# A change to a kernel

A Trainium2 kernel in raw Bass. Each change is traced through the code before it is run; then its result is given, and at the end why.

## The inputs

From the reference program:

~~~python
D_MODEL = 1024
BATCH = 1
SEQ = 256
DEPTH = 2
GRID_W = 64
CTX_LEN = 256
POS_BASE = 10000.0
LN_EPS = 1e-6
SSM_HEADS = 24
SSM_HEAD_DIM = 64
D_INNER = SSM_HEADS * SSM_HEAD_DIM
SSM_GROUPS = 4
HEADS_PER_GROUP = SSM_HEADS // SSM_GROUPS
SSM_STATE = 128
CONV_W = 5
CONV_CH = D_INNER + 2 * SSM_GROUPS * SSM_STATE
CHUNK = 128
FOURIER_GROUPS = 4
FOURIER_GROUP_DIM = 256
FOURIER_W = FOURIER_GROUPS * FOURIER_GROUP_DIM
N_BRANCH = 2
OFF_XBC = D_INNER
OFF_DT = OFF_XBC + CONV_CH
OFF_FOUR = OFF_DT + 2 * SSM_HEADS
OFF_GATE = OFF_FOUR + FOURIER_W
N_IN = OFF_GATE + N_BRANCH * D_MODEL
N_EXPERTS = 64
TOP_K = 8
N_EXPERT_GROUPS = 8
TOPK_GROUPS = 4
EXPERT_FF = 256
SHARED_FF = 256
ROUTE_SCALE = 2.5
MOE_BLOCK = 128
DEEPNORM_ALPHA = (2 * DEPTH) ** 0.25
DEEPNORM_BETA = (8 * DEPTH) ** -0.25
kernel_name = 'hybrid_ssd_fourier_moe_diffusion_block'
~~~

The reference program's inputs, by name, type and shape:

~~~text
x: float32 [1, 256, 1024]
c: float32 [1, 1024]
ctx: float32 [1, 256, 1024]
c_ctx: float32 [1024]
w_ada: float32 [2, 1024, 6144]
b_ada: float32 [2, 6144]
w_in: float32 [2, 1024, 7216]
conv_w: float32 [2, 5, 2560]
conv_b: float32 [2, 2560]
dt_bias: float32 [2, 2, 24]
a_log: float32 [2, 2, 24]
d_skip: float32 [2, 24]
ssm_norm_w: float32 [2, 1536]
w_br_ssm: float32 [2, 1536, 1024]
w_br_four: float32 [2, 1024, 1024]
w_out: float32 [2, 1024, 1024]
ln1_g: float32 [2, 1024]
ln1_b: float32 [2, 1024]
ln2_g: float32 [2, 1024]
ln2_b: float32 [2, 1024]
router_w: float32 [2, 1024, 64]
router_bias: float32 [2, 64]
w1: float32 [2, 64, 1024, 256]
w3: float32 [2, 64, 1024, 256]
w2: float32 [2, 64, 256, 1024]
ws1: float32 [2, 1024, 256]
ws3: float32 [2, 1024, 256]
ws2: float32 [2, 256, 1024]
~~~

## The kernel

This version passes the check below. Parts that the changes do not touch are left out, as marked.

~~~python
import concourse.bass as bass
from concourse import mybir
import numpy as np
from contextlib import ExitStack
F32 = mybir.dt.float32
I32 = mybir.dt.int32
ACT = mybir.ActivationFunctionType
ALU = mybir.AluOpType
AX = mybir.AxisListType
P = 128
D = 1024
KD = D // P
SEQ = 256
NT = SEQ // P
# ... lines 15 to 29 left out
NE, FF, TOPK, NGRP, TOPG = 64, 256, 8, 8, 4
# ... lines 31 to 42 left out
C_ID, C_LE, C_GE, C_LT, C_ONE = 0, 128, 256, 384, 512
# ... lines 44 to 83 left out
    pos = np.concatenate([np.broadcast_to(er[:, None], (rows, grid_w, D // 2)),
                          np.broadcast_to(ec[None], (rows, grid_w, D // 2))], -1)
    return pack, dft, np.ascontiguousarray(pos.reshape(SEQ, D).astype(np.float32))
CALLS = [(0, 1, True), (0, 0, True), (1, 1, False), (1, 0, True)]
TILES = {0: [0, 1], 1: [2, 3]}
MOE_TILES = {0: [2, 3, 0, 1], 1: [0, 1]}
ADA_W = 512
ADA_WIDE = 4
ADA_LATE = 16
NEXT_RING = 3
# ... lines 94 to 99 stand in the diff
        return None
    n = {"four": j, "xbc": 4 + j, "z": 14 + j}.get(kind, ADA_LATE)
    return n if n < ADA_LATE else None
def slabs_of(m, full):
    main = []
    if full:
        main += [("four", j) for j in range(4)]
    main += [("dt", 0)]
    main += [("xbc", j) for j in range(10 if full else 8)]
    if full:
        main += [("z", j) for j in range(6)]
# ... lines 111 to 116 left out
    if full:
# ... lines 118 to 124 left out
SLABS = [(m, kind, j) for m, (_, _, full) in enumerate(CALLS) for kind, j in slabs_of(m, full)]
# ... lines 126 to 136 left out
class Stage:
    def __init__(self, sem, counts):
        self.sem, self.counts = sem, counts
    def at(self, m, k):
        assert 0 < k <= self.counts[m]
        return sum(self.counts[:m]) + k
    def all(self, m):
        return sum(self.counts[:m + 1])
def hybrid_block_kernel(nc, ins, consts, dfts, grid, out, scratch):
    ctx = ExitStack()
    with ctx:
# ... lines 148 to 151 left out
        def stage(name, full, part=0):
            return Stage(sem(name), [full if f else part for _, _, f in CALLS])
        xres = sb("xres", [P, 4, D])
        cst = sb("cst", [P, NC_COLS])
        ident, tri_le, tri_ge, tri_lt, ones = (cst[:, o:o + P] for o in (C_ID, C_LE, C_GE, C_LT, C_ONE))
# ... lines 157 to 173 left out
        def carve(n, at=None):
# ... lines 175 to 180 left out
        uT = carve(KD * SEQ).rearrange("p (k t) -> p k t", k=KD)
# ... lines 182 to 208 left out
        uT_of, mT_of, lnx_of = [uT, uT, uT, mT], [mT, mT, mT, uT], [lnx, lnx, lnx, zs_row]
# ... lines 210 to 212 left out
        dtv = carve(NT * 48).rearrange("p (c n) -> p c n", c=NT)
        adt = carve(NT * 48).rearrange("p (c n) -> p c n", c=NT)
        acu = carve(NT * 96).rearrange("p (c n) -> p c n", c=NT)
        eac = carve(NT * 48).rearrange("p (c n) -> p c n", c=NT)
        dec = carve(NT * 48).rearrange("p (c n) -> p c n", c=NT)
        ecd = carve(NT * 48).rearrange("p (c n) -> p c n", c=NT)
        sp = [carve(NT * 48).rearrange("p (c n) -> p c n", c=NT) for _ in range(4)]
# ... lines 220 to 280 left out
        psum = ctx.enter_context(nc.psum_tensor("psum", [P, 8, 512], F32))
        bank = [psum[:, i, :] for i in range(8)]
# ... lines 283 to 305 left out
        t_uT = stage("u_ready", 2, 2)
        t_acc = stage("conv_first_tap", 10, 8)
        t_cv = stage("conv_done", 10, 8)
        t_cs = stage("conv_silu", 10, 8)
        t_ctp = stage("conv_transposed", 8, 8)
        t_xs = stage("conv_token_major", 8, 8)
        t_ex = stage("dt_halves_copied_then_exp_then_cumulated_exp_then_inverse_dt", 4, 3)
        t_dt = stage("dt_raw_scaled_cumulated_decay", 4, 4)
        t_acp = stage("dt_folded_then_cumulated_product", 2, 2)
        t_w = Stage(sem("weighted_x_ready"), [16 if c[1] else 8 for c in CALLS])
        t_stp = Stage(sem("state_product"), [16 if c[1] else 8 for c in CALLS])
        t_st = Stage(sem("state_ready"), [16 if c[1] else 8 for c in CALLS])
# ... lines 318 to 377 left out
        def _(sp):
# ... lines 379 to 411 left out
            def slab(m, kind, j):
# ... lines 413 to 426 left out
                c0, cn = {"four": (OFF_FOUR, SW), "xbc": (OFF_XBC, SW), "z": (0, SW), "dt": (OFF_DT, HALF),
# ... lines 428 to 452 left out
            def rows_after(m, kind, j):
                if (kind, j) == ("z", 3):
                    store_heads(m)
                if (kind, j) in SSD_SLABS:
                    q = SSD_SLABS.index((kind, j))
# ... lines 458 to 471 left out
            for l in range(DEPTH):
# ... lines 473 to 481 left out
                for m, (cl, _, full) in enumerate(CALLS):
                    if cl == l:
                        for n_, (kind, j) in enumerate(slabs_of(m, full)):
                            slab(m, kind, j)
                            if full:
                                rows_after(m, kind, j)
                            if m == 0 and n_ == NSLOT - 1:
                                streams()
                            if full and n_ == 3 * NSLOT:
# ... lines 491 to 573 left out
        def _(pe):
            mm = nc.tensor.matmul
            tp = nc.tensor.transpose
            pe.wait_ge(s_const, 16)
            def sum_result(lc, i):
# ... lines 579 to 582 left out
                for j in range(ON_PE[lc][i]):
                    if j % 2 == 0:
                        pe.wait_ge(e_yin[j // 2], 16 * (i + 1 + (nt0 if lc else 0)))
                    for half in range(2):
                        last = mm(bank[banks[half]], diag[i][:, j, :], yall[i % 2][:, j, half * 512:(half + 1) * 512],
                                  start=j == 0, stop=j == ON_PE[lc][i] - 1)
                last.then_inc(e_sum, 1)
            for l in range(DEPTH):
                pe.wait_ge(s_csil, 2)
                def fourth_products(o, w, j, n):
                    lo = 2 * (ADA_LATE - 1 - j)
                    for k in range(KD):
                        q = 32 * (k % 4)
                        i_ = mm(o[q:q + 32, :], csil[:, k, lo:lo + 32], w[:, k, :], start=j == 0 and k < 4, stop=j == n - 1 and k >= 4,
                                skip_group_check=True)
                    return i_
                def fold(o, part, n, w):
                    for c in range(n):
                        i_ = mm(o[:, w * c:w * (c + 1)], part[:, c * P:(c + 1) * P], fold4[:, 0:w], start=True, stop=True)
# ... lines 602 to 616 left out
                            params_transposed()
                    wide_fold(bank[2], 0, EARLY_SUM)
                else:
                    sum_result(0, 0)
                    params_transposed()
                    sum_result(0, 1)
                def heads_product(m):
                    for c in range(NT):
                        mm(bank[2][0:32, c * P:(c + 1) * P], adt[:, c, 0:32], tri_le, start=True, stop=True)
# ... lines 626 to 638 stand in the diff
                        mm(bank[5 + 2 * (i % 2)][:, 0:GW], btok[:, c, g * STATE:(g + 1) * STATE], wst[:, i % 2, :],
                           start=True, stop=True).then_inc(t_stp.sem, 1)
                def u_transposes(m, t):
                    pe.wait_ge(t_lnx.sem, t_lnx.at(m, t + 1))
                    for k in range(KD):
                        last = tp(psum[:, 3 + 2 * t + k // 4, (k % 4) * P:(k % 4 + 1) * P], lnx_of[m][:, t, k * P:(k + 1) * P], ident)
                    last.then_inc(t_utp.sem, 1)
                def u2_transposes(i):
                    pe.wait_ge(s["u2_normed"], of(l, "u2_normed", i + 1))
# ... lines 648 to 652 left out
                for m, (cl, stream, full) in enumerate(CALLS):
                    if cl != l:
                        continue
                    uT, mT = uT_of[m], mT_of[m]
                    if m not in (AHEAD, BETWEEN):
                        for t in range(NT):
                            u_transposes(m, t)
                            if m == AHEAD - 1:
                                sum_result(0, 2 + t)
                    pe.wait_ge(t_uT.sem, t_uT.at(m, 2))
# ... lines 663 to 670 left out
                    def channel_major(kind, j, rhs, ks, between=None):
                        w, o = begin(kind, j)
                        for a in range(2):
                            for k in range(ks):
                                last = mm(o[:, a, :], w[:, k, a * P:(a + 1) * P], rhs[:, k, :],
                                          start=k == 0, stop=k == ks - 1, skip_group_check=True)
                                if (a, k) == (1, ks - 1):
                                    last.then_inc(s_slab, 1)
                                if between:
                                    between(a * ks + k + 1)
                    def token_major(kind, j, lhs, cols, between=None):
                        w, o = begin(kind, j)
                        for a in range(NT):
                            for k in range(KD):
                                last = mm(o[:, a, 0:cols], lhs[:, k, a * P:(a + 1) * P], w[:, k, 0:cols], start=k == 0, stop=k == KD - 1,
# ... lines 686 to 688 left out
                                if between:
                                    between(a * KD + k + 1)
                    def out_half(a, pair, unit):
                        b = BANK_NO[(m, "wo", unit)]
                        who, cnt = freed(b - 2)
                        pe.wait_ge(s_read[who], cnt)
                        for q, j in enumerate(pair):
                            n = SLAB_NO[(m, "wo", j)]
                            pe.wait_ge(s_slab_in[n % NSLOT], 16 * (n // NSLOT + 1))
                            for k in range(KD):
                                last = mm(bank[b % 2][:, q * SW:(q + 1) * SW], mT[:, k, a * P:(a + 1) * P], ring[n % NSLOT][:, k, :],
                                          start=k == 0, stop=k == KD - 1, skip_group_check=True)
                            if a == NT - 1:
# ... lines 702 to 708 stand in the diff
                        o = bank[2 + 5 * (j % 2)]
                        for a in range(2):
                            ch = 2 * j + a
                            src = cxt[:, (2 * j + a) % 4, :] if ch < XT_TILES else bT[:, ch - XT_TILES, :]
# ... lines 713 to 718 stand in the diff
                    def late_ada(kind, j):
                        n = ada_after(m, kind, j)
                        if n is None:
                            return
                        no = SLAB_NO[(m, "ada", n)]
                        pe.wait_ge(s_slab_in[no % NSLOT], 16 * (no // NSLOT + 1))
                        fourth_products(bank[3][:, 0:SW], ring[no % NSLOT], n, ADA_LATE).then_inc(s_slab, 1)
# ... lines 726 to 733 stand in the diff
                        pe.wait_ge(e_comb[0], 5)
                    def dt_halves():
                        w, _ = begin("dt", 0)
                        o = bank[BANK_NO[(m, "dt", 0)] % 2]
                        for k in range(KD // 2):
                            for h in range(2):
                                last = mm(o[h * HALF:(h + 1) * HALF, 0:SEQ], w[:, h * (KD // 2) + k, 0:HALF], uT[:, h * (KD // 2) + k, :],
                                          start=k == 0, stop=k == KD // 2 - 1, skip_group_check=True)
                        last.then_inc(s_slab, 1)
                    def dt_fold(done):
                        if done == 4:
                            pe.wait_ge(t_ex.sem, t_ex.at(m, 1))
                            o = bank[BANK_NO[(m, "dt", 0)] % 2]
                            for c in range(NT):
# ... lines 748 to 773 stand in the diff
                            pe.wait_ge(t_sm.sem, t_sm.at(m, it))
                        else:
                            pe.wait_ge(t_ctc.sem, t_ctc.at(m, 1))
                            pe.wait_ge(t_cs.sem, t_cs.at(m, 10))
                        mm(bank[2][:, 2 * P:3 * P], bT[:, g, c * P:(c + 1) * P], cT[:, g, c * P:(c + 1) * P], start=True, stop=True).then_inc(t_sc.sem, 1)
                    if full:
# ... lines 780 to 789 stand in the diff
                        def feature_dft(g):
                            if g >= 2:
                                pe.wait_ge(t_f1c.sem, t_f1c.at(m, g - 1))
                            for t in range(NT):
                                o = bank[3 + 2 * (g % 2) + t][:, 0:2 * FH]
                                for k in range(2):
                                    last = mm(o, fT[:, 2 * g + k, t * P:(t + 1) * P], dft[:, 0, k, :], start=k == 0, stop=k == 1)
                            last.then_inc(t_f1.sem, 1)
                        def token_dft(g):
# ... lines 799 to 802 left out
                            for a in range(2):
                                for at, n, src, c0 in ((a * FH, FH, a, 0), (2 * FH + a * TH, TH, FH + a, FH)):
                                    for t in range(NT):
                                        last = mm(o[:, at:at + n], fA[:, g % 2, t, src:src + P], dft[:, 1, t, c0:c0 + n], start=t == 0, stop=t == 1)
# ... lines 807 to 810 left out
                        pe.wait_ge(t_st.sem, t_st.all(m))
# ... lines 812 to 817 left out
                    if full:
                        def y_products(it):
# ... lines 820 to 823 left out
                            else:
                                pe.wait_ge(t_st.sem, t_st.all(m))
                            for r in range(HPG):
                                h = g * HPG + r
                                last = mm(bank[5][:, r * HD:(r + 1) * HD], seg[it % 2][0][:, r, :], xs[:, c, h * HD:(h + 1) * HD],
                                          start=True, stop=True)
                            for d in range(2):
                                which = c if d == 0 else 1 - c
                                if stream == 0 or which == 1:
                                    last = mm(bank[6 + d][:, 0:GW], cT[:, g, c * P:(c + 1) * P],
# ... lines 834 to 836 left out
                        pe.wait_ge(t_xs.sem, t_xs.at(m, 8))
                        for it in range(8):
                            j = it // 2
                            w, o = begin("g2" if it % 2 == 0 else "bf", j)
                            rhs = uT if it % 2 == 0 else fO
                            for a in range(2):
                                for k in range(KD):
                                    last = mm(o[:, a, :], w[:, k, a * P:(a + 1) * P], rhs[:, k, :], start=k == 0, stop=k == KD - 1, skip_group_check=True)
# ... lines 845 to 849 left out
                    if full:
                        for j in range(4):
                            channel_major("g1", j, uT, KD)
# ... lines 853 to 863 left out
                        for j in range(4):
                            w, o = begin("bsa", j)
                            w2, _ = begin("bsb", j)
                            for a in range(2):
                                for k in range(6):
                                    last = mm(o[:, a, :], w[:, k, a * P:(a + 1) * P], ynT[:, k, :], start=k == 0, stop=False)
                                if a == 1:
                                    last.then_inc(s_slab, 1)
                                for k in range(6):
                                    last = mm(o[:, a, :], w2[:, k, a * P:(a + 1) * P], ynT[:, 6 + k, :], start=False, stop=k == 5)
                            last.then_inc(s_slab, 1)
                        for k in range(KD):
                            pe.wait_ge(t_gd.sem, t_gd.at(m, k + 1))
                            last = mm(psum[:, 3 + k // 4, (k % 4) * P:(k % 4 + 1) * P], ones, lnx[:, 0, k * P:(k + 1) * P], start=True, stop=True)
# ... lines 878 to 889 left out
                def logits(i):
# ... lines 891 to 895 left out
                    for k in range(KD):
                        pe.wait_ge(s["u2_ready"], of(l, "u2_ready", KD * i + k + 1))
                        last = mm(bank[2][:, 0:NE], u2T[:, k, i * P:(i + 1) * P], rw[:, k, :], start=k == 0, stop=k == KD - 1)
# ... lines 899 to 902 left out
                def up(o, lhs, w, between=None):
                    for k in range(KD):
                        if k == KD // 2 and between:
                            between()
                        last = mm(o.rearrange("p (a n) -> p a n", a=2), lhs(k), w[:, k, :, :], start=k == 0, stop=k == KD - 1)
# ... lines 908 to 912 left out
                def down(src, w):
                    for half in range(2):
                        for k in range(2):
                            last = mm(bank[5 + half][:, :], src[:, k, :], w[:, k, half * 512:(half + 1) * 512], start=k == 0, stop=k == 1)
                    return last
                def shared_up(i, between=None):
# ... lines 919 to 923 left out
                    up(bank[i % 2], lambda k: u2T[:, k, i * P:(i + 1) * P], w13[2], between).then_inc(s["shared_up"], 1)
# ... lines 925 to 937 left out
                def g2_rows(v):
# ... lines 939 to 942 left out
                    for k in range(KD):
                        pe.wait_ge(s["g2_diag"], of(l, "g2_diag", v * KD + k + 1))
                        last = mm(psum[:, k // 4, (k % 4) * P:(k % 4 + 1) * P], ones, gdiag[v][:, k * P:(k + 1) * P], start=True, stop=True)
                    last.then_inc(s["g2_rows"], 1)
                def count_tokens():
                    pe.wait_ge(s["routed"], of(l, "routed", nt // 2))
                    for c in range(nt):
                        for b in range(c):
                            mm(bank[7][:, c * NE:(c + 1) * NE], ones, msk[:, b, :], start=b == 0, stop=False)
                        mm(bank[7][:, c * NE:(c + 1) * NE], tri_lt, msk[:, c, :], start=c == 0, stop=True)
                    for b in range(nt):
                        last = mm(bank[7][:, 4 * NE:5 * NE], ones, msk[:, b, :], start=b == 0, stop=b == nt - 1)
# ... lines 955 to 958 left out
                def slot_table():
                    for i in range(nt):
                        pe.wait_ge(s["onehots"], of(l, "onehots", 2 * i + 2))
                        for j in range(TOPK):
                            c = slice(j % 2 * HALF, (j % 2 + 1) * HALF)
                            last = mm(bank[7][c, 0:P], onec[i][:, j, :], onep[i][:, j, :], start=i == 0 and j < 2, stop=i == nt - 1 and j >= 6)
                    last.then_inc(s["plan_products"], 1)
                    pe.wait_ge(s["table_copied"], of(l, "table_copied", 1))
                    mm(bank[7][:, 2 * P:2 * P + HALF], tabT, cst[:, C_FOLD:C_FOLD + HALF], start=True, stop=True).then_inc(s["plan_products"], 1)
# ... lines 968 to 1021 left out
                def pair_up(i, rounds, between=None):
# ... lines 1023 to 1027 left out
                    for k in range(KD):
                        if k == KD // 2 and between:
                            between()
                        for b in range(2):
                            c = slice(b * HALF, (b + 1) * HALF)
                            last = mm(bank[0][c, :].rearrange("p (a n) -> p a n", a=2), xTe[0][:, k, c], w13[b][:, k, :, :],
                                      start=k == 0, stop=k == KD - 1)
                    last.then_inc(z["up"], 1)
                def alone_up(i, rounds, between):
# ... lines 1037 to 1040 left out
                    up(bank[1], lambda k: xTe[1][:, k, :], w13[2], between).then_inc(z["up"], 1)
# ... lines 1042 to 1049 left out
                def pair_down(i, rounds):
# ... lines 1051 to 1053 left out
                    for half in range(2):
                        for k in range(2):
                            for b in range(2):
                                c = slice(b * HALF, (b + 1) * HALF)
                                last = mm(bank[5 + half][c, :], hT[0][:, k, c], w2s[b][:, k, half * 512:(half + 1) * 512],
# ... lines 1059 to 1093 left out
        def _(act):
            a_ = nc.scalar.activation
            count = {"chain": 0, "ln": 0}
            def link(ins_):
                count["chain"] += 1
                ins_.then_inc(s_achain, 1)
                act.wait_ge(s_achain, count["chain"])
# ... lines 1101 to 1105 left out
            for l in range(DEPTH):
# ... lines 1107 to 1111 left out
                link(a_(aneg[:, :], hpar[:, 48:96], ACT.Exp))
# ... lines 1113 to 1115 left out
                for m, (cl, stream, full) in enumerate(CALLS):
                    if cl != l:
                        continue
                    def u_copies(m, t):
# ... lines 1120 to 1124 left out
                        last.then_inc(t_uT.sem, 1)
                    act.wait_ge(s_modc, 2 * l + 1)
                    if m != AHEAD:
# ... lines 1128 to 1133 left out
                    def conv_silu(j):
                        act.wait_ge(t_cv.sem, t_cv.at(m, j + 1))
                        if j < 6 and j >= 2:
                            act.wait_ge(t_ctp.sem, t_ctp.at(m, j - 1))
                        for a in range(2):
                            ch = 2 * j + a
                            if ch < XT_TILES:
                                dst = cxt[:, ch % 4, :]
                            elif ch < XT_TILES + GROUPS:
                                dst = bT[:, ch - XT_TILES, :]
                            else:
                                dst = cT[:, ch - XT_TILES - GROUPS, :]
                            last = a_(dst, cacc[:, ch % 4, :], ACT.Silu)
                        last.then_inc(t_cs.sem, 1)
                    def conv_out(j):
                        act.wait_ge(t_ctp.sem, t_ctp.at(m, j + 1))
                        src = bank[2 + 5 * (j % 2)].rearrange("p (c n) -> p c n", c=NT)
                        dst = xs[:, :, j * SW:(j + 1) * SW] if j < 6 else btok[:, :, (j - 6) * SW:(j - 5) * SW]
                        a_(dst, src, ACT.Copy).then_inc(t_xs.sem, 1)
                    def late_copy(kind, j):
                        if ada_after(m, kind, j) != ADA_LATE - 1:
                            return
                        act.wait_ge(s_slab, SLAB_NO[(m, "ada", ADA_LATE - 1)] + 1)
                        a_(late_part, bank[3][:, 0:SW], ACT.Copy).then_inc(s_ada_row, 1)
                    if full:
                        for j in range(4):
                            src = product("four", j)
                            a_(fT[:, 2 * j:2 * j + 2, :], src.rearrange("p (a t) -> p a t", a=2), ACT.Copy).then_inc(s_read["act"], 1)
                            late_copy("four", j)
# ... lines 1163 to 1168 stand in the diff
                        if j >= 2:
                            act.wait_ge(t_cs.sem, t_cs.at(m, j - 1))
                        for a in range(2):
                            ch = 2 * j + a
                            last = a_(cacc[:, ch % 4, :], src[:, a * SEQ:(a + 1) * SEQ], ACT.Identity,
                                      scale=par[:, 60 + 2 * 20 + ch:61 + 2 * 20 + ch], bias=par[:, 160 + ch:161 + ch])
                        last.then_inc(t_acc.sem, 1)
                        late_copy("xbc", j)
                        if j >= 1:
# ... lines 1178 to 1194 stand in the diff
                        a_(sp[2], sp[1], ACT.Exp, scale=-1.0).then_inc(t_ex.sem, 1)
                        for j in range(6):
                            src = product("z", j)
                            a_(zs[:, :, j * SW:(j + 1) * SW], src.rearrange("p (c n) -> p c n", c=NT), ACT.Silu).then_inc(s_read["act"], 1)
                            if j == 0:
                                act.wait_ge(t_ctm.sem, t_ctm.at(m, 1))
                                a_(cumT[0:HALF, :, :], bank[2][0:HALF, 0:NT * P].rearrange("p (c l) -> p c l", c=NT), ACT.Copy).then_inc(t_ctc.sem, 1)
                            late_copy("z", j)
                        for g in range(GROUPS):
# ... lines 1204 to 1209 left out
                        def decay(it):
# ... lines 1211 to 1213 left out
                            for r in range(HPG):
                                i_ = a_(f[:, r, :], f[:, r, :], ACT.Relu, scale=-1.0, bias=acu[:, c, h0 + r:h0 + r + 1])
                            link(i_)
                            act.wait_ge(t_seg.sem, t_seg.at(m, it + 1))
                            a_(v, v, ACT.Exp).then_inc(t_exp.sem, 1)
                            for r in range(HPG):
                                i_ = a_(f[:, r, :], f[:, r, :], ACT.Exp, scale=-1.0, bias=log_dt[:, c, h0 + r:h0 + r + 1])
# ... lines 1221 to 1348 left out
        def _(dve):
            V = nc.vector
            count = {"chain": 0, "ln": 0}
            def link(ins_):
                count["chain"] += 1
                ins_.then_inc(s_chain, 1)
                dve.wait_ge(s_chain, count["chain"])
# ... lines 1356 to 1368 left out
            def norm(dst, src, last=None):
                statistics(src)
                inverse_root(mv[:, 1:2], 1.0)
                i_ = V.tensor_scalar(dst, src, mv[:, 0:1], rsq[:, 3:4], ALU.subtract, ALU.mult)
# ... lines 1373 to 1376 left out
            def post_norm(t, tmp, which):
                statistics(tmp)
                dve.wait_ge(s_lnrow, 32 * (which + 1))
                link(V.scalar_tensor_tensor(tmp, tmp, mv[:, 0:1], lnrow[:, 0, :], ALU.subtract, ALU.mult))
                inverse_root(mv[:, 1:2], 1.0)
                return V.scalar_tensor_tensor(xres[:, t, :], tmp, rsq[:, 3:4], lnrow[:, 1, :], ALU.mult, ALU.add)
            def modulate(lo, hi, src, wide_by):
                n = (hi - lo) // wide_by
                for c in range(wide_by):
                    last = V.tensor_tensor(modc[:, lo + c:hi:wide_by, :], src[:, 2 * n * c:2 * n * (c + 1)].rearrange("p (j v) -> p j v", v=2),
                                           par[:, lo + c:hi:wide_by].unsqueeze(2).to_broadcast([P, n, 2]), ALU.add)
                link(last)
                plain = [o for o in (8, 32) if lo <= o < hi]
# ... lines 1390 to 1414 left out
            def add_results(l, i):
                t, done = MOE_TILES[l][i], i + 1 + (nt0 if l else 0)
# ... lines 1417 to 1419 left out
                dve.wait_ge(e_yin[k // 2], 16 * done)
                dve.wait_ge(e_yin[TOPK // 2 - 1], 16 * done)
# ... lines 1422 to 1425 left out
                dve.wait_ge(e_sum, done)
# ... lines 1427 to 1445 left out
            for l in range(DEPTH):
# ... lines 1447 to 1456 left out
                for m, (cl, stream, full) in enumerate(CALLS):
# ... lines 1458 to 1464 left out
                    dve.wait_ge(t_acp.sem, t_acp.at(m, 1))
# ... lines 1466 to 1469 left out
                    V.scalar_tensor_tensor(sp[0], sp[2], -1.0, sp[2], ALU.mult, ALU.max).then_inc(t_dt.sem, 1)
                    dve.wait_ge(t_ex.sem, t_ex.at(m, 2))
                    link(V.tensor_scalar(sp[3], sp[1], 2.0, None, ALU.add))
                    link(V.reciprocal(sp[3], sp[3]))
                    link(V.tensor_tensor(sp[1], sp[1], sp[3], ALU.mult))
                    link(V.tensor_tensor(sp[3], sp[1], sp[1], ALU.mult))
                    link(V.tensor_scalar(sp[0], sp[3], 2.0 / 17, None, ALU.mult))
                    for d_ in (15, 13, 11, 9, 7, 5, 3):
                        link(V.scalar_tensor_tensor(sp[0], sp[0], 2.0 / d_, sp[3], ALU.add, ALU.mult))
                    link(V.scalar_tensor_tensor(sp[0], sp[0], 2.0, sp[1], ALU.add, ALU.mult))
# ... lines 1480 to 1486 stand in the diff
                            sh = tap - CONVW // 2
                            lo, hi = max(0, -sh), min(SEQ, SEQ - sh)
                            for a in range(2):
                                ch = 2 * j + a
                                dst = cacc[:, ch % 4, lo:hi]
                                i_ = V.scalar_tensor_tensor(dst, src[:, a * SEQ + lo + sh:a * SEQ + hi + sh],
                                                            par[:, 60 + tap * 20 + ch:61 + tap * 20 + ch], dst, ALU.mult, ALU.add)
                                if tap == 4 and a == 1:
                                    i_.then_inc(t_cv.sem, 1)
                                    dve.wait_ge(t_cv.sem, t_cv.at(m, j + 1))
# ... lines 1497 to 1513 stand in the diff
                        if i >= 2:
                            dve.wait_ge(t_stp.sem, t_stp.at(m, i - 1))
                        h0 = d * HEADS + g * HPG
                        V.tensor_tensor(wst[:, i % 2, :].rearrange("p (h d) -> p h d", h=HPG),
                                        xs[:, c, g * GW:(g + 1) * GW].rearrange("p (h d) -> p h d", h=HPG),
                                        dec[:, c, h0:h0 + HPG].unsqueeze(2).to_broadcast([P, HPG, HD]), ALU.mult).then_inc(t_w.sem, 1)
                    def state_add(i, d, c, g, dst, prev):
                        dve.wait_ge(t_stp.sem, t_stp.at(m, i + 1))
                        h0 = d * HEADS + g * HPG
                        src = bank[5 + 2 * (i % 2)][:, 0:GW].rearrange("p (h d) -> p h d", h=HPG)
                        hsl = slice(g * HPG, (g + 1) * HPG)
                        if prev is None:
                            V.tensor_copy(dst[:, hsl, :], src).then_inc(t_st.sem, 1)
                        else:
                            link(V.tensor_tensor(dst[:, hsl, :], prev[:, hsl, :],
                                                 ecd[:, c, h0:h0 + HPG].unsqueeze(2).to_broadcast([P, HPG, HD]), ALU.mult))
                            V.tensor_tensor(dst[:, hsl, :], dst[:, hsl, :], src, ALU.add).then_inc(t_st.sem, 1)
# ... lines 1531 to 1547 left out
                    if full:
                        dsk = hpar[:, 96:120]
                        log_dt, from_row = sp[0], sp[1]
                        dve.wait_ge(t_ex.sem, t_ex.at(m, 4))
# ... lines 1552 to 1554 left out
                        link(V.tensor_tensor(from_row, acu[:, :, 0:48], log_dt, ALU.subtract))
                        def head(it):
# ... lines 1557 to 1559 left out
                            for r in range(HPG):
                                h = HEADS + g * HPG + r
                                i_ = V.tensor_scalar(v[:, r, :], v[:, r, :], from_row[:, c, h:h + 1], log_dt[:, c, h:h + 1], ALU.subtract, ALU.min)
# ... lines 1563 to 1565 left out
                            V.tensor_tensor(sm[:, 0, :], src, tri_le, ALU.mult)
                            V.tensor_tensor(sm[:, 1, :], src, tri_ge, ALU.mult).then_inc(t_sm.sem, 1)
                        def weigh(it):
                            dve.wait_ge(t_exp.sem, t_exp.at(m, 2 * it + 1))
                            dve.wait_ge(t_sm.sem, t_sm.at(m, it + 1))
                            f, v = seg[it % 2]
                            sm = smask[it % 2]
                            link(V.tensor_tensor(v, v, sm[:, 1, :].unsqueeze(1).to_broadcast([P, HPG, P]), ALU.mult))
                            dve.wait_ge(t_exp.sem, t_exp.at(m, 2 * it + 2))
                            link(V.tensor_tensor(f, f, sm[:, 0, :].unsqueeze(1).to_broadcast([P, HPG, P]), ALU.mult))
                            V.tensor_tensor(f, f, v, ALU.add).then_inc(t_lm.sem, 1)
# ... lines 1577 to 1582 left out
                        def tail(it):
# ... lines 1584 to 1591 left out
                            for d in range(2):
                                w_ = c if d == 0 else 1 - c
                                if stream == 0 or w_ == 1:
                                    h0 = d * HEADS + g * HPG
                                    link(V.tensor_tensor(v3(y1), v3(bank[6 + d][:, 0:GW]), hb(eac[:, c, h0:h0 + HPG]), ALU.mult))
# ... lines 1597 to 1603 left out
                        def unfold(g):
# ... lines 1605 to 1611 left out
                            for a in range(2):
                                f_ = fO[:, 2 * g + a, :]
                                V.tensor_tensor(f_[:, 1:P], cos_[:, a, 1:P], half[:, a, :], ALU.add if a else ALU.subtract)
                                last = V.tensor_tensor(f_[:, SEQ - 1:P:-1], cos_[:, a, 1:P], half[:, a, :], ALU.subtract if a else ALU.add)
                            last.then_inc(t_f2c.sem, 1)
                        unfold(0)
                        unfold(1)
                        head(0)
                        unfold(2)
                        unfold(3)
                        weigh(0)
# ... lines 1623 to 1631 stand in the diff
                        dve.wait_ge(t_h.sem, t_h.at(m, 2))
                        for c in range(NT):
                            dve.wait_ge(t_ss.sem, t_ss.at(m, c + 1))
                            inverse_root(rss[:, c, 0:1], 1.0 / DIN)
                            V.tensor_scalar(zs[:, c, :], zs[:, c, :], rsq[:, 3:4], None, ALU.mult).then_inc(t_yn.sem, 1)
                        for k in range(KD):
                            V.tensor_scalar(lnx[:, 0, k * P:(k + 1) * P], ident, modc[:, 16 + k, stream:stream + 1], None, ALU.mult).then_inc(t_gd.sem, 1)
                        for j in range(4):
                            dve.wait_ge(s_slab, SLAB_NO[(m, "bsb", j)] + 1)
                            dve.wait_ge(s_read["act"], freed(BANK_NO[(m, "g1", j)])[1])
# ... lines 1642 to 1722 left out
                full, halves = fcum[:, NE - 1:NE], hcum[:, NE - 1:NE]
                def plan_steps():
# ... lines 1725 to 1730 left out
                    link(V.tensor_tensor(nhalf, nhalf, nfull, ALU.subtract))
                    link(V.tensor_tensor_scan(fcum, ones[:, 0:NE], nfull, 0.0, ALU.mult, ALU.add))
                    link(V.tensor_tensor_scan(hcum, ones[:, 0:NE], nhalf, 0.0, ALU.mult, ALU.add))
                    link(V.tensor_tensor(t0, full, halves, ALU.add))
                    link(V.tensor_tensor(t1, t0, full, ALU.add))
# ... lines 1736 to 1740 left out
                    link(V.tensor_scalar(extra, full, steps, 0.0, ALU.subtract, ALU.max))
                    link(V.tensor_tensor(free, steps, extra, ALU.subtract))
                def expert_list():
# ... lines 1744 to 1746 left out
                    link(V.tensor_tensor(t0, single, full, ALU.mult))
# ... lines 1748 to 1751 left out
                    link(V.scalar_tensor_tensor(t1, steps, 2.0, full, ALU.mult, ALU.subtract))
                    link(V.scalar_tensor_tensor(in_h, single, t1, in_h, ALU.mult, ALU.add))
                    link(V.tensor_tensor(t1, paired, extra, ALU.mult))
                    link(V.tensor_tensor(in_h, in_h, t1, ALU.subtract))
# ... lines 1756 to 1759 left out
                    link(V.tensor_tensor(cf, cf, ch, ALU.subtract))
# ... lines 1761 to 1767 left out
                def place_experts(between=None):
                    link(V.tensor_scalar(twice, free, 2.0, None, ALU.mult))
                    link(V.tensor_scalar(to_b, free, -1.0, float(HALF * NB), ALU.mult, ALU.add))
                    link(V.tensor_scalar(to_s, full, steps, -float(STEPS + HALF * NB), ALU.subtract, ALU.add))
                    link(V.tensor_scalar(past, steps, -1.0, float(STEPS), ALU.mult, ALU.add))
                    if between:
                        between()
                    link(V.tensor_scalar(away, extra, float(STEPS), None, ALU.add))
                    first_h, in_b, in_s = (w[:, 0:NE] for w in work)
                    link(V.tensor_tensor(first_h, hcum, nhalf, ALU.subtract))
# ... lines 1778 to 1783 left out
                    link(V.tensor_tensor(nhalf, fcum, nfull, ALU.subtract))
                def place_tokens(between=None):
# ... lines 1786 to 1796 left out
                    if between:
                        between()
                    link(V.scalar_tensor_tensor(g_, ps, float(NB), row(hfrom), ALU.mult, ALU.add))
                    link(V.tensor_tensor(f_, f_, g_, ALU.subtract))
# ... lines 1801 to 1928 left out
            def link(ins_):
                count["chain"] += 1
                ins_.then_inc(s_pchain, 1)
                gp.wait_ge(s_pchain, count["chain"])
# ... lines 1933 to 1989 left out
def kernel(**inputs):
# ... lines 1991 to 2010 left out
    scratch = {
        "cum": nc.dram_tensor("cumulated", (NT, 2 * HEADS, P), F32, kind="Internal").ap(),
# ... lines 2013 to 2018 left out
~~~

## The check

Each version is built for the chip and then run in the instruction-level simulator with its race detector on. The run must end, and the outputs must be finite and agree with the reference within bounds. A version can fail by a data race, a semaphore race, a deadlock, NaN or inf, wrong values, a read of memory that it has not written, or a refusal by the build. The simulator fills memory that was never written with NaN and refuses most reads of bytes that still belong to an earlier tile. The race detector takes semaphore waits and drains, with what follows from them, as order. Queue order serves between TensorE's matmuls and transposes, except in the row-tile case below; on another engine it does not order a compute instruction's write after an earlier compute instruction's read, whatever the distance. It also counts as data races, when nothing orders them, two engines on one PSUM bank and 32-partition quadrant, reads included; two matmuls from different row tiles of one tiling mode into one bank and quadrant; and two Pool instructions in which different Q7 cores both read or both write the same 16 partitions, the cores being counted from each operand's start partition. A wait on an engine's compute instruction covers its earlier compute instructions. Most reads of SBUF or PSUM bytes last written under another tensor's name are refused, padding included.

## Change 1, to the kernel above

~~~diff
--- before.py
+++ after.py
@@ -94,6 +94,10 @@
 LATE_CALLS = (0, 3)
 AHEAD = 3
 BETWEEN = 1
+STATE_LAG = 2
+STATE_FROM = 14
+LAST_TRANSPOSES = (4, 18)
+CUMULATED_AT = 4
 ON_PE = {0: (6, 7, 6, 6), 1: (5, 6)}
 def ada_after(m, kind, j):
     if m not in LATE_CALLS:
@@ -626,13 +630,13 @@
                         last = mm(bank[2][32:HALF, c * P:(c + 1) * P], adt[:, c, 16:48], tri_ge, start=True, stop=True)
                     last.then_inc(t_ctm.sem, 1)
                 def state_products(m, full, lo, hi):
-                    for i in range(lo, min(hi, t_st.counts[m])):
+                    for i in range(max(lo, 0), min(hi, t_st.counts[m])):
                         c, g = ((0, 1) if i < 8 else (1, 0))[i % 8 // GROUPS], i % GROUPS
                         if i == 0:
+                            pe.wait_ge(t_xs.sem, t_xs.at(m, 7))
+                            pe.wait_ge(t_dt.sem, t_dt.at(m, 3))
+                        if i == 2:
                             pe.wait_ge(t_xs.sem, t_xs.at(m, 8))
-                            pe.wait_ge(t_dt.sem, t_dt.at(m, 3))
-                            if full:
-                                heads_product(m)
                         pe.wait_ge(t_w.sem, t_w.at(m, i + 1))
                         if i >= 2:
                             pe.wait_ge(t_st.sem, t_st.at(m, i - 1))
@@ -702,7 +706,7 @@
                                 last.then_inc(s_slab, 1)
                         if a < NT - 1:
                             last.then_inc(t_wo.sem, 1)
-                    def conv_transpose(j):
+                    def conv_transpose(m, j):
                         pe.wait_ge(t_cs.sem, t_cs.at(m, j + 1))
                         if j >= 2:
                             pe.wait_ge(t_xs.sem, t_xs.at(m, j - 1))
@@ -713,6 +717,13 @@
                             for c in range(NT):
                                 last = tp(o[:, c * SW + a * P:c * SW + (a + 1) * P], src[:, c * P:(c + 1) * P], ident)
                         last.then_inc(t_ctp.sem, 1)
+                    def cumulated_products(m):
+                        pe.wait_ge(t_dt.sem, t_dt.at(m, 2))
+                        for c in range(NT):
+                            mm(bank[5][:, c * 96:c * 96 + 24], tri_le, adt[:, c, 0:24], start=True, stop=True)
+                            mm(bank[5][:, c * 96 + 24:c * 96 + 48], tri_ge, adt[:, c, 24:48], start=True, stop=True)
+                            last = mm(bank[5][:, c * 96 + 48:c * 96 + 96], ones, adt[:, c, :], start=True, stop=True)
+                        last.then_inc(t_acp.sem, 1)
                     def late_fold():
                         pe.wait_ge(s_ada_row, late_sum(m))
                         fold(bank[6], late_part, SW // P, 2 * ADA_LATE)
@@ -726,8 +737,13 @@
                     if full:
                         for j in range(4):
                             def between(done):
-                                if m == AHEAD and done % 4 == 0:
-                                    state_products(m - 1, False, 4 * j + done // 4 - 1, 4 * j + done // 4)
+                                if m == AHEAD:
+                                    n_ = 2 * KD * j + done
+                                    if n_ in LAST_TRANSPOSES:
+                                        conv_transpose(m - 1, 6 + LAST_TRANSPOSES.index(n_))
+                                    if n_ >= STATE_FROM and (n_ - STATE_FROM) % 4 == 0:
+                                        p_ = (n_ - STATE_FROM) // 4
+                                        state_products(m - 1, False, p_, p_ + 1)
                             channel_major("four", j, uT, KD, between)
                             late_ada("four", j)
                     if m == 2:
@@ -748,26 +764,30 @@
                                 last = mm(o[:, SEQ + c * 48:SEQ + (c + 1) * 48], dt_part[:, c * P:(c + 1) * P], cst[:, C_FOLD:C_FOLD + 48],
                                           start=True, stop=True, skip_group_check=True)
                             last.then_inc(t_acp.sem, 1)
+                    def early_products(j):
+                        def between(done):
+                            if j == 0:
+                                dt_fold(done)
+                            if m == AHEAD and j == 0 and done in (3, 7):
+                                state_products(m - 1, False, 13 + done // 3, 14 + done // 3)
+                            if full and j == CUMULATED_AT and done == KD:
+                                cumulated_products(m)
+                            if not full and j == 7 and done == 12:
+                                pe.wait_ge(t_uT.sem, t_uT.at(AHEAD, 2))
+                                cumulated_products(m)
+                        return between
                     dt_halves()
+                    if m == AHEAD:
+                        state_products(m - 1, False, 13, 14)
                     for j in range(10 if full else 8):
-                        channel_major("xbc", j, uT, KD, dt_fold if j == 0 else None)
+                        channel_major("xbc", j, uT, KD, early_products(j))
                         late_ada("xbc", j)
                         if m == 2 and j == 2:
                             pe.wait_ge(e_comb[0], 7)
                         if 2 <= j < 10:
-                            conv_transpose(j - 2)
+                            conv_transpose(m, j - 2)
                         if m == AHEAD - 1 and j >= 5 and j < 7:
                             u_transposes(AHEAD, j - 5)
-                    if not full:
-                        conv_transpose(6)
-                        conv_transpose(7)
-                        pe.wait_ge(t_uT.sem, t_uT.at(AHEAD, 2))
-                    pe.wait_ge(t_dt.sem, t_dt.at(m, 2))
-                    for c in range(NT):
-                        mm(bank[5][:, c * 96:c * 96 + 24], tri_le, adt[:, c, 0:24], start=True, stop=True)
-                        mm(bank[5][:, c * 96 + 24:c * 96 + 48], tri_ge, adt[:, c, 24:48], start=True, stop=True)
-                        last = mm(bank[5][:, c * 96 + 48:c * 96 + 96], ones, adt[:, c, :], start=True, stop=True)
-                    last.then_inc(t_acp.sem, 1)
                     def scores_product(it):
                         c, g = it // GROUPS, it % GROUPS
                         if it:
@@ -780,10 +800,14 @@
                         for j in range(6):
                             def between(done):
                                 if done in (5, 10):
-                                    state_products(m, True, 3 * j + done // 5 - 1, 3 * j + done // 5)
+                                    p_ = 3 * j + done // 5 - 1 - STATE_LAG
+                                    state_products(m, True, p_, p_ + 1)
                             token_major("z", j, uT, SW, between)
                             late_ada("z", j)
-                            state_products(m, True, 3 * j + 2, 3 * j + 3)
+                            if j == 0:
+                                pe.wait_ge(t_xs.sem, t_xs.at(m, 8))
+                                heads_product(m)
+                            state_products(m, True, 3 * j + 2 - STATE_LAG, 3 * j + 3 - STATE_LAG)
                             if m in LATE_CALLS and j == 2:
                                 late_fold()
                         scores_product(0)
@@ -1163,6 +1187,11 @@
                     a_(dt_part, product("dt", 0)[:, 0:SEQ], ACT.Copy).then_inc(t_ex.sem, 1)
                     act.wait_ge(t_dt.sem, t_dt.at(m, 1))
                     a_(sp[1], sp[0], ACT.Exp, scale=-1.0).then_inc(t_ex.sem, 1)
+                    def cumulated_exps():
+                        act.wait_ge(t_dt.sem, t_dt.at(m, 3))
+                        a_(eac[:, :, :], acu[:, :, 0:48], ACT.Exp)
+                        a_(ecd[:, :, :], acu[:, :, 48:96], ACT.Exp)
+                        a_(sp[3], sp[2], ACT.Exp).then_inc(t_ex.sem, 1)
                     nx = 10 if full else 8
                     for j in range(nx):
                         src = product("xbc", j)
@@ -1178,17 +1207,18 @@
                             conv_silu(j - 1)
                         if 3 <= j:
                             conv_out(j - 3)
+                        if j == (CUMULATED_AT + 2 if full else 7):
+                            cumulated_exps()
                         if m == AHEAD - 1 and j >= 5 and j < 7:
                             u_copies(AHEAD, j - 5)
-                    conv_silu(nx - 1)
-                    conv_out(nx - 3) if nx == 10 else conv_out(5)
-                    if nx == 8:
+                    if full:
+                        conv_silu(9)
+                        conv_out(7)
+                    else:
+                        conv_out(5)
                         conv_out(6)
+                        conv_silu(7)
                         conv_out(7)
-                    act.wait_ge(t_dt.sem, t_dt.at(m, 3))
-                    a_(eac[:, :, :], acu[:, :, 0:48], ACT.Exp)
-                    a_(ecd[:, :, :], acu[:, :, 48:96], ACT.Exp)
-                    a_(sp[3], sp[2], ACT.Exp).then_inc(t_ex.sem, 1)
                     if full:
                         act.wait_ge(t_ex.sem, t_ex.at(m, 3))
                         link(a_(sp[1], sp[0], ACT.Ln))
@@ -1480,7 +1510,16 @@
                     link(V.scalar_tensor_tensor(dtv[:, :, :], sp[2], 0.0, sp[0], ALU.max, ALU.add))
                     link(V.tensor_scalar(sp[0], dtv[:, :, :], 1.0e-37, None, ALU.max))
                     V.tensor_tensor(adt[:, :, :], dtv[:, :, :], aneg[:, :].unsqueeze(1).to_broadcast([P, NT, 48]), ALU.mult).then_inc(t_dt.sem, 1)
+                    def cumulated():
+                        dve.wait_ge(t_acp.sem, t_acp.at(m, 2))
+                        link(V.tensor_copy(acu[:, :, :], bank[5][:, 0:NT * 96].rearrange("p (c n) -> p c n", c=NT)))
+                        V.tensor_tensor(sp[2], acu[:, :, 48:96], acu[:, :, 0:48], ALU.subtract).then_inc(t_dt.sem, 1)
+                    def decayed_dt():
+                        dve.wait_ge(t_ex.sem, t_ex.at(m, 3))
+                        V.tensor_tensor(dec[:, :, :], sp[3], dtv[:, :, :], ALU.mult).then_inc(t_dt.sem, 1)
                     for j in range(10 if full else 8):
+                        if not full and j == 7:
+                            cumulated()
                         src = product("xbc", j)
                         dve.wait_ge(t_acc.sem, t_acc.at(m, j + 1))
                         for tap in (0, 1, 3, 4):
@@ -1497,17 +1536,18 @@
                                 elif a == 1 or tap == 4:
                                     link(i_)
                         dve.sem_inc(s_read["dve"], 1)
+                        if full and j == CUMULATED_AT + 1:
+                            cumulated()
+                        if full and j == CUMULATED_AT + 3:
+                            decayed_dt()
                         if m == AHEAD - 1 and j == 0:
                             add_results(0, 3)
                         if m == AHEAD - 1 and j == 2:
                             results_norm(0, 3, which - 1)
                         if m == AHEAD - 1 and j >= 3 and j < 5:
                             norm(lnx_of[AHEAD][:, j - 3, :], xres[:, TILES[CALLS[AHEAD][1]][j - 3], :], t_lnx.sem)
-                    dve.wait_ge(t_acp.sem, t_acp.at(m, 2))
-                    link(V.tensor_copy(acu[:, :, :], bank[5][:, 0:NT * 96].rearrange("p (c n) -> p c n", c=NT)))
-                    V.tensor_tensor(sp[2], acu[:, :, 48:96], acu[:, :, 0:48], ALU.subtract).then_inc(t_dt.sem, 1)
-                    dve.wait_ge(t_ex.sem, t_ex.at(m, 3))
-                    V.tensor_tensor(dec[:, :, :], sp[3], dtv[:, :, :], ALU.mult).then_inc(t_dt.sem, 1)
+                    if not full:
+                        decayed_dt()
                     dve.wait_ge(t_xs.sem, t_xs.at(m, 6))
                     dve.wait_ge(t_dt.sem, t_dt.at(m, 4))
                     def state_round(i, d, c, g, dst, prev):
@@ -1623,9 +1663,9 @@
                         for it in range(1, 8):
                             head(it)
                             tail(it - 1)
-                            weigh(it)
                             if it % 2 == 0:
                                 merge_four(it // 2 - 1)
+                            weigh(it)
                         merge_four(3)
                         tail(7)
                     if full:
~~~

### Trace

1. The hunks, in the diff's order.
- Constants: `STATE_LAG`, `STATE_FROM = 14`, `LAST_TRANSPOSES = (4, 18)`, `CUMULATED_AT = 4`.
- `state_products`: `lo` is clamped. At `i == 0` the waits are `t_xs` 7 and `t_dt` 3, and at `i == 2` the wait is `t_xs` 8. `heads_product` leaves. Banks 5 and 7.
- `conv_transpose(m, j)`: takes the call. Banks 2 and 7.
- `cumulated_products(m)`: new function around the old block, bank 5, `t_dt` 2, `t_acp`.
- "four" loop for `m == AHEAD`: runs transposes 6 and 7 and the state products of call 2.
- xbc loop on PE: `early_products`, with state products 13 to 15 and the cumulated products inside; the old tail block is removed.
- z loop: lag of 2, a `t_xs` 8 wait and `heads_product` after z 0.
- ACT: `cumulated_exps` moves into the conv loop; the tail order for call 2 changes.
- DVE: `cumulated` and `decayed_dt` move into the conv loop.
- DVE: `merge_four` goes before `weigh`.

2. Full calls, cumulated products. PE issues them inside xbc 4 at `done == 8`, behind `pe.wait_ge(t_dt.sem, t_dt.at(m, 2))`. Does the DVE raise `t_dt` 2 early enough? The `adt` write with its increment stands before the conv loop, so it does. DVE takes bank 5 after conv 5 on `t_acp` 2, and ACT takes `t_dt` 3 at its j = 6. DVE takes `t_ex` 3 at j = 7. Each wait looks back to an earlier loop trip of the other engine, and no cycle forms.

3. Who held bank 5 before that? In call 0 it was `u_transposes` t = 1 (banks 5 and 6), read by ACT, and `pe.wait_ge(t_uT.sem, t_uT.at(m, 2))` orders it. In call 3 it was state product 14 of call 2, read by DVE `state_add`. The `t_dt` 2 of call 3 comes later in DVE program order, and a wait covers earlier instructions.

4. SBUF targets of the moved ACT work. `eac`, `ecd` and `sp[3]` are written after `t_dt` 3 of the same call. DVE readers of the previous call's values precede that increment on DVE, and the `sp[3]` chain on DVE precedes it too. Later `a_(sp[2], sp[1], ...)` follows the ACT wait on `t_ex` 3, so the read of `sp[2]` by the last Exp has finished.

5. Call 2, not full: 8 xbc slabs. At xbc 7, done 12, PE waits `t_uT.at(AHEAD, 2)`. ACT raises that at its j = 6, after `u_transposes(AHEAD, 1)`, which PE issued after xbc 6. Bank 5 is then free of u data. DVE `cumulated()` at the top of j = 7 waits `t_acp` 2, which needs only done 12. ACT `cumulated_exps` at j = 7 needs `t_dt` 3. There is no cycle here.

6. Call 2's PE xbc loop transposes j = 0 to 5 only. ACT then runs `conv_out(5)`, `conv_out(6)`, `conv_silu(7)`, `conv_out(7)`. Transpose 6 comes at n_ = 4 of call 3's "four" slabs and waits `t_cs` 7 (`conv_silu(6)`, in ACT's j = 7) and `t_xs` 5 (`conv_out(4)`, same trip). Transpose 7 at n_ = 18 waits `t_cs` 8 and `t_xs` 6 (`conv_out(5)`). ACT does not need "four" 0 read before that, since only "four" 2 reuses that bank. No deadlock results.

7. State products of call 2, by hand. With KD = 8, n_ = 16·j + done.
- n_ = 14: p_ = 0. `i == 0` waits `t_xs` 7 and `t_dt` 3, then `t_w` 1, and writes bank 5. DVE's copy of bank 5 into `acu` is covered by `t_dt` 3. `btok` group 0 comes from `conv_out(6)`, the seventh increment.
- n_ = 18 (j = 1, done 2): both branches hold. 18 is in `LAST_TRANSPOSES`, so `conv_transpose(2, 7)` runs first; (18 − 14) % 4 = 0 gives p_ = 1.

8. Which bank does each use at n_ = 18? The transpose has `o = bank[2 + 5 * (j % 2)]`, which for j = 7 is bank 7, columns 0 to 511 over two c blocks of 256. The state product writes `bank[5 + 2 * (i % 2)][:, 0:GW]`, which for i = 1 is bank 7 again, columns 0 to 383 (6 heads of 64). Both cover all 128 partitions.

9. Between the two, ACT must read bank 7 in `conv_out(7)`, which waits `t_ctp` 8 and raises `t_xs` 8. Does PE wait for it before i = 1? For i = 1 neither `if i == 0` nor `if i == 2` applies, and neither does `if i >= 2`. The only wait is `pe.wait_ge(t_w.sem, t_w.at(m, 2))`. The `t_xs` 8 wait stands at i = 2, n_ = 22, too late.

10. Could `t_w` 2 imply `conv_out(7)`? The DVE waits printed before the rounds are `t_xs` 6 and `t_dt` 4, and the `i >= 2` test skips `t_stp` for this weight. The weight reads `xs`, not `btok`, so it needs no later `t_xs`. `t_dt` 4 follows `t_ex` 3, which ACT raises before its tail. The lines that call the rounds (1531 to 1547) are left out, and nothing printed adds an order. PE can therefore write bank 7 straight after the transposes, while ACT's copy is pending or running. The Trainium skill's page "PSUM — Partial Sum Buffer" says that two engines on one bank and quadrant at once raise a collision, reads included, and nothing arbitrates. The overwrite would also put state sums into `btok` groups 2 and 3.

11. The full calls meet the same two banks differently. With lag 2, z 0 gives p_ = −2 and −1, and the range from `max(lo, 0)` = 0 to a non-positive `hi` is empty. Then `t_xs` 8 is awaited, and only after that do `heads_product` (bank 2) and product 0 run. Product 1 follows, so bank 7 is safe there. The last index is 3·5 + 2 − 2 = 15, so 16 products are covered.

12. In call 3 the products at n_ = 14, 18, ..., 62 are p_ 0 to 12, then 13 after `dt_halves`, then 14 and 15 at done 3 and 7 of xbc 0. All 16 are issued. `dt_fold` at done 4 waits ACT only, so DVE still in state rounds does not block it.

13. `merge_four` before `weigh`: at it = 2 it follows `tail(1)` and needs the g2 and bf products of j = 0. The PE lines that place `y_products` among them (845 to 849) are left out. On the printed lines no hang is shown.

14. Weighing: the one fault that follows from printed lines is PE's state product 1 of call 2 against ACT's `conv_out(7)` on PSUM bank 7, with no wait between them. It does not depend on a narrow schedule, because ACT cannot start that read before the transposes which immediately precede the overwrite. The race detector would report it before the wrong `btok` values reach the output. The forecast is a data race.

Verdict before the run: it fails with a data race (chance of passing: 6 in 100).

### Result

The version failed with a data race.

~~~text
PsumBankConflict: PSUM bank conflict (core 0): Activation READ(psum) and the earlier PE WRITE(psum) both use PSUM bank 7, partitions 0-31, and nothing orders them: the earlier instruction is PE instruction #3908 and engine Activation is only synchronized with PE instructions through #3907.
Prior Instruction I-4810 :  PE Matmult wait:S[weighted_x_ready]>=26 out=[dt.float32@psum_set+3584:[[4096, 128], [1, 384]]] in=[dt.float32@arena_set+30976:[[39728, 128], [1, 384]], dt.float32@arena_set+18560:[[39728, 128], [1, 128]]] start_tensor_calc=True stop_tensor_calc=True tile_size=(128, 128) tile_position=(0, 0)  update:S[state_product]++1
Current Instruction I-7600 : ACT Activation wait:S[conv_transposed]>=24 out=[dt.float32@arena_set+18688:[[39728, 128], [512, 2], [1, 256]]] in=[dt.float32@psum_set+3584:[[4096, 128], [1, 512]], 0, 1, 0] func=ActivationFunctionType.Copy  update:S[conv_token_major]++1
~~~

## Trying a fix

Steps 8 to 10 already found this. PE #3908, waiting `weighted_x_ready` >= 26 (16 + 8 + 2), is product 1 of call 2; ACT's read on `conv_transposed` >= 24 is `conv_out(7)`. The `t_xs` 8 wait belongs at `i == 1`, the first bank 7 product.

~~~diff
--- before.py
+++ after.py
@@ -636,5 +636,5 @@
                             pe.wait_ge(t_xs.sem, t_xs.at(m, 7))
                             pe.wait_ge(t_dt.sem, t_dt.at(m, 3))
-                        if i == 2:
+                        if i == 1:
                             pe.wait_ge(t_xs.sem, t_xs.at(m, 8))
                         pe.wait_ge(t_w.sem, t_w.at(m, i + 1))
~~~

Product 1 now starts after ACT has read bank 7, and products 2 and 3 still follow that wait. ACT needs only transpose 7, issued just before at `n_ == 18`, so no cycle forms; full calls already waited for `t_xs` 8. Bank 5 and product 0 stay covered by `t_dt` 3 and `t_xs` 7. The remaining risk is a fault hidden in call 3 or in `merge_four` before `weigh`, whose partners are left out; a pass is more likely. Chance of passing: 79 in 100.

The patched version passed the check.

The patched version passed the check; it was not run on a chip. The run shows that the moved `t_xs` 8 wait is enough for product 1 and that the check found no fault hidden behind it, though no hunk was tested alone. It is a cure. It gives up an overlap: at `n_ == 18` PE must await `conv_out(7)` directly after transpose 7, with no slab product between. An earlier second entry in `LAST_TRANSPOSES`, beside the moved wait, could restore one.

## Why change 1 failed

The rule that decides the case is the one in the check and on the Trainium skill's page "PSUM — Partial Sum Buffer": two engines on one bank and quadrant need order, reads included. Before the change, `t_xs.at(m, 8)` was awaited at `i == 0`, ahead of every state product. A chip would be harmed too: that page reports an error and wrong reads, and the copy could take state sums into `btok`.

The trace in hindsight. The forecast was right, and by the real cause. Steps 8 and 9 decided it.

Step 1 has two slips. "`early_products`, with state products 13 to 15 ... inside": only 14 and 15 are inside; 13 follows `dt_halves()`, as step 12 says. "`cumulated` and `decayed_dt` move into the conv loop": for call 2 `decayed_dt()` stays after the loop.

The message settles step 10's doubt about the left-out round calls: nothing orders the pair. Step 13 rested partly on left-out lines; the patched version keeps that hunk and finishes, so no hang arises there.

To carry over. When a PE step is slotted between other products and an old wait is split over later iterations, list the PSUM bank and quadrants of each neighbouring write. Check that a wait, or what follows from one, orders another engine's read of the earlier one before the very next write to that bank and quadrant.
